# A change to a kernel

A Trainium2 kernel in Tile. Each change is traced through the code before it is run; then its result is given, and at the end why.

## The inputs

From the reference program:

~~~python
D_MODEL = 1024
BATCH = 1
SEQ = 4096
DEPTH = 1
HEAD_DIM = 64
SB_HEADS = 8
SW_HEADS = 8
SW_KV_HEADS = 2
SB_WIDTH = SB_HEADS * HEAD_DIM
SW_WIDTH = SW_HEADS * HEAD_DIM
SW_KV_WIDTH = SW_KV_HEADS * HEAD_DIM
MIX_WIDTH = SB_WIDTH + SW_WIDTH
WINDOW = 128
BLOCK = 128
RMS_EPS = 1e-6
NEG_INF = -1e30
IN_SPLIT_SIZES = (SB_WIDTH, SB_WIDTH, SB_WIDTH, SB_WIDTH, SW_WIDTH, SW_KV_WIDTH, SW_KV_WIDTH, SW_WIDTH)
IN_WIDTH = 4 * SB_WIDTH + 2 * SW_WIDTH + 2 * SW_KV_WIDTH
kernel_name = "hymba_stickbreak_swa_sink_adaln"
_drawn_inputs = setup_inputs
def setup_inputs(seed: int = 0) -> dict:
    key = jax.random.key(seed)
    ks = jax.random.split(key, 11)
    D = D_MODEL
    x = jax.random.normal(ks[0], (BATCH, SEQ, D), jnp.float32)
    c = jax.random.normal(ks[1], (BATCH, D), jnp.float32)
    w_ada = jax.random.normal(ks[2], (DEPTH, D, 3 * D), jnp.float32) * (0.5 * D ** -0.5)
    b_ada = jax.random.normal(ks[3], (DEPTH, 3 * D), jnp.float32) * 0.01
    norm_g = 1.0 + 0.01 * jax.random.normal(ks[4], (DEPTH, D), jnp.float32)
    w_in = jax.random.normal(ks[5], (DEPTH, D, IN_WIDTH), jnp.float32) * (D ** -0.5)
    sinks = jax.random.normal(ks[6], (DEPTH, SW_HEADS), jnp.float32) * 0.5
    w_out = jax.random.normal(ks[7], (DEPTH, MIX_WIDTH, D), jnp.float32) * (MIX_WIDTH ** -0.5)
    final_g = 1.0 + 0.01 * jax.random.normal(ks[8], (D,), jnp.float32)
    return {"x": x, "c": c, "w_ada": w_ada, "b_ada": b_ada, "norm_g": norm_g,
            "w_in": w_in, "sinks": sinks, "w_out": w_out, "final_g": final_g}
def setup_inputs(seed=0):
    import zlib
    import numpy as np
    out = dict(_drawn_inputs(seed))
    spreads = {}
    factors = {'b_ada': 8.0, 'norm_g': 8.0, 'sinks': 200.0, 'final_g': 200.0}
    for name, (base, spread) in spreads.items():
        noise = np.random.default_rng([zlib.crc32(name.encode()), seed]).standard_normal(out[name].shape)
        drawn = base * np.exp(spread * noise) if base else spread * noise
        out[name] = __import__('jax').numpy.asarray(drawn.astype(out[name].dtype))
    for name, factor in factors.items():
        out[name] = (out[name] * factor).astype(out[name].dtype)
    return out
~~~

## The kernel

This version passes the check below. Parts that the changes do not touch are left out, as marked.

~~~python
from contextlib import ExitStack
import concourse.bass as bass
import concourse.tile as tile
from concourse import mybir
from concourse._compat import with_exitstack
F32 = mybir.dt.float32
F16 = mybir.dt.float16
BF16 = mybir.dt.bfloat16
I32 = mybir.dt.int32
AF = mybir.ActivationFunctionType
ALU = mybir.AluOpType
PSUM = bass.MemoryType.PSUM
DRAM = bass.MemoryType.DRAM
D = 1024
KD = D // 128
NCH = 26
SBQ, SBK, SBV, SBG, SWQ, SWK, SWV, SWG = 0, 4, 8, 12, 16, 20, 21, 22
T = 512
NB = T // 128
EPS = 1e-6
HS = 16.0
WS = 1024.0
PROJ = 1.0 / (HS * WS)
YS = 1.0 / 16.0
# ... lines 25 to 30 stand in the diff
        self.tc, self.nc = tc, tc.nc
        self.x, self.c, self.w_ada, self.b_ada, self.norm_g = x[0], c, w_ada[0], b_ada, norm_g
# ... lines 33 to 39 stand in the diff
        self.const = p
        d = ctx.enter_context(tc.tile_pool(name="dram", bufs=1, space=DRAM))
        self.wsc = [d.tile([128, KD, 2, 128], F16, name=f"wsc{i}") for i in range(NCH)]
        self.ident = p.tile([128, 128], F32, name="ident")
        self.wo = p.tile([128, KD, 2, D], F16, name="wo")
# ... lines 45 to 50 stand in the diff
        self.sink = p.tile([128, 8], F32, name="sink")
        self.nsink = p.tile([128, 8], F32, name="nsink")
        self.mh = p.tile([128, 1], F32, name="mh")
        self.alive = p.tile([128, 4], F32, name="alive")
    def open_work(self, ctx, sfx, bufs):
        self.P = {}
        for nm, n in bufs.items():
            kw = dict(space=PSUM) if nm in ("mm", "z", "pv") else {}
            self.P[nm] = ctx.enter_context(self.tc.tile_pool(name=nm + sfx, bufs=n, **kw))
    def f32t(self):
        return self.P["f"].tile([128, D], F32, tag="f", name="f")
    def mm(self):
        return self.P["mm"].tile([128, 512], F32, tag="mm", name="mm")
    def setup_small(self):
        nc = self.nc
        P = self.P
        rows = P["f"].tile([40, 128], F32, tag="f", name="rows")
        nc.sync.dma_start(out=rows[0:8, :], in_=self.c.rearrange("o (k p) -> (o k) p", p=128))
        nc.sync.dma_start(out=rows[8:16, :], in_=self.norm_g.rearrange("o (k p) -> (o k) p", p=128))
        nc.sync.dma_start(out=rows[16:40, :], in_=self.b_ada.rearrange("o (k p) -> (o k) p", p=128))
        nc.gpsimd.memset(self.ident, 0.0)
# ... lines 72 to 77 stand in the diff
        col = self.const.tile([128, 40], F32, name="col")
        nc.vector.tensor_copy(col, ps[:, 0:40])
        cond = self.const.tile([128, KD], F32, name="cond")
# ... lines 81 to 133 stand in the diff
        nc.vector.tensor_scalar(out=self.nsink, in0=self.sink, scalar1=-1.0, scalar2=None, op0=ALU.mult)
        rel = self.P["y32"].tile([128, 256], F32, tag="y32", name="rel")
        nc.gpsimd.iota(rel, pattern=[[-1, 256]], base=128, channel_multiplier=1,
                       allow_small_or_imprecise_dtypes=True)
        nc.vector.tensor_scalar(out=self.bias, in0=rel, scalar1=-1.0, scalar2=None, op0=ALU.mult)
        nc.gpsimd.affine_select(out=self.bias, in_=self.bias, pattern=[[-1, 256]], compare_op=ALU.is_ge,
                                fill=NEG, base=128, channel_multiplier=1)
        nc.gpsimd.affine_select(out=self.bias, in_=self.bias, pattern=[[1, 256]], compare_op=ALU.is_ge,
                                fill=NEG, base=-1, channel_multiplier=-1)
        nc.gpsimd.memset(self.d1, 1.0)
        nc.gpsimd.affine_select(out=self.d1, in_=self.d1, pattern=[[0, 4], [1, 256]], compare_op=ALU.is_ge,
                                fill=0.0, base=-128, channel_multiplier=-1)
# ... lines 146 to 174 stand in the diff
            nc.vector.scalar_tensor_tensor(out=t, in0=t, scalar=WS, in1=st["gb"], op0=ALU.mult, op1=ALU.mult)
            nc.scalar.activation(self.wo[:, m, 0, :], t, AF.Copy)
            nc.vector.tensor_tensor(out=self.wo[:, m, 1, :], in0=t, in1=self.wo[:, m, 0, :], op=ALU.subtract)
        def first():
            load(0)
        def step(i):
# ... lines 181 to 208 stand in the diff
        nc.gpsimd.tensor_scalar(out=r, in0=ssq, scalar1=1.0 / D, scalar2=EPS, op0=ALU.mult, op1=ALU.add)
        nc.gpsimd.tensor_tensor(out=r, in0=r, in1=self.mh, op=ALU.pow)
        return r
    def x_load(self, src):
        xt = self.f32t()
        self.nc.sync.dma_start(out=xt, in_=src)
        return xt
    def ssq(self, xt):
        junk = self.P["h32"].tile([128, D], BF16, tag="h32", name="junk")
        ssq = self.P["sm"].tile([128, 1], F32, tag="ssq", name="ssq")
        self.nc.scalar.activation(junk, xt, AF.Square, accum_out=ssq)
        return self.rinv(ssq)
    def x_norm(self, xt):
        r = self.ssq(xt)
        self.nc.vector.tensor_scalar(out=xt, in0=xt, scalar1=r, scalar2=None, op0=ALU.mult)
    def x_items(self, s, row0):
        nc = self.nc
        st = {}
        def load(g):
            if g == 0:
                self.hT[s] = self.P["hT"].tile([128, KD, 2, T], F16, tag="hT", name="hT")
            for b in (2 * g, 2 * g + 1):
                st[b] = self.x_load(self.x[bass.ds(row0 + b * 128, 128), :])
        def norm(g):
            for b in (2 * g, 2 * g + 1):
                self.x_norm(st[b])
        def tr(g, k):
            hT = self.hT[s]
            ps = self.mm()
            for j in range(2):
                for i in range(2):
                    kk = k + j
                    nc.tensor.transpose(ps[:, j * 256 + i * 128: j * 256 + (i + 1) * 128],
                                        st[2 * g + i][:, kk * 128:(kk + 1) * 128], self.ident)
            h = self.P["h32"].tile([128, 2, 256], F32, tag="h32", name="h32")
            for j in range(2):
                kk = k + j
                nc.scalar.activation(h[:, j, :], ps[:, j * 256:(j + 1) * 256], AF.Identity,
                                     bias=self.s16[:, kk:kk + 1], scale=self.a16[:, kk:kk + 1])
            cols = slice(g * 256, (g + 1) * 256)
            nc.vector.tensor_copy(hT[:, k:k + 2, 0, cols], h)
            nc.gpsimd.tensor_tensor(out=hT[:, k:k + 2, 1, cols], in0=h, in1=hT[:, k:k + 2, 0, cols], op=ALU.subtract)
        out = []
        for g in range(2):
            out.append(([(0.0, lambda g=g: load(g))], [(0.0, lambda g=g: norm(g))],
                        [(440.0, lambda g=g, k=k: tr(g, k)) for k in range(0, KD, 2)]))
        return out
    def chunk_items(self, s, c, evac):
        nc = self.nc
        st = {}
        items = []
# ... lines 260 to 266 stand in the diff
                    nc.tensor.matmul(out=ps, lhsT=w[:, k, a, :], rhs=hT[:, k, b, :],
                                     start=(k == 0 and i == 0), stop=(k == KD - 1 and i == 2))
            if k0 == KD - 2:
                evac(ps)
                del self.wq[(s, c)]
        for k0 in range(0, KD, 2):
            items.append((1300.0, lambda k0=k0: part(k0)))
        return items
    def split_heads(self, ps, dst, scale=(PROJ, PROJ)):
        nc = self.nc
        a, b = scale
        nc.scalar.activation(dst[0:64, 0], ps[0:64], AF.Copy, scale=a)
        nc.scalar.activation(dst[64:128, 1], ps[64:128], AF.Copy, scale=b)
        nc.vector.scalar_tensor_tensor(out=dst[64:128, 0], in0=ps[0:64], scalar=a, in1=dst[0:64, 0],
                                       op0=ALU.mult, op1=ALU.subtract)
        nc.vector.scalar_tensor_tensor(out=dst[0:64, 1], in0=ps[64:128], scalar=b, in1=dst[64:128, 1],
                                       op0=ALU.mult, op1=ALU.subtract)
    def evac_q(self, s, pair):
        def f(ps):
            nc = self.nc
            t = self.P["q"].tile([128, 2, 2, T], F16, tag="q", name="q")
# ... lines 288 to 293 left out
    def evac_k(self, s, pair, pool):
        def f(ps):
            t = self.P[pool].tile([128, 2, T], F16, tag=pool, name=pool)
# ... lines 297 to 299 left out
    def evac_g(self, s, pair):
        def f(ps):
            nc = self.nc
            t = self.P["gs"].tile([128, T], F32, tag="gs", name="gs")
            nc.scalar.activation(t, ps, AF.Sigmoid, scale=PROJ)
            nc.vector.scalar_tensor_tensor(out=t, in0=ps, scalar=PROJ * YS / WS, in1=t, op0=ALU.mult, op1=ALU.mult)
            self.g[(s, pair)] = t
        return f
    def v_items(self, s, blk0):
        nc = self.nc
        st = {}
        def evac(ps, tb, cols):
            if tb not in st:
                st[tb] = self.v[blk0 + tb] = self.P["v"].tile([128, 2, 640], F16, tag="v", name="v")
            else:
                self.vready.add(blk0 + tb)
            t = st[tb]
            nc.scalar.activation(t[:, 0, cols], ps, AF.Copy, scale=PROJ)
            nc.vector.scalar_tensor_tensor(out=t[:, 1, cols], in0=ps, scalar=PROJ, in1=t[:, 0, cols],
                                           op0=ALU.mult, op1=ALU.subtract)
        def part(tb, k0):
            if k0 == 0:
                st["ps"] = self.mm()
            hT, ps = self.hT[s], st["ps"]
# ... lines 324 to 329 left out
        def shared(tb):
            hT = self.hT[s]
# ... lines 332 to 344 left out
        items.append([(1350.0, lambda tb=tb: shared(tb)) for tb in range(NB)])
        return items
    def att_s1(self, s, pair, g, st):
        nc = self.nc
        P = self.P
# ... lines 350 to 352 left out
        kp = self.kp[4 if sw else pair]
# ... lines 354 to 371 left out
        if g == 0 and (not sw or pair == 7):
            nc.sync.dma_start(out=kp, in_=kt[:, :, T - 128:T])
        if not sw:
            nb = P["nb"].tile([128, 4, 256], F32, tag="nb", name="nb")
            be = P["beta"].tile([128, 4, 256], F32, tag="beta", name="beta")
            nc.scalar.activation(nb, z, AF.Sigmoid, scale=-0.125)
            nc.scalar.activation(be, z, AF.Sigmoid, scale=0.125)
            nc.gpsimd.affine_select(out=be[:, :, 128:256], in_=be[:, :, 128:256], pattern=[[0, 4], [-1, 128]],
                                    compare_op=ALU.is_ge, fill=0.0, base=-1, channel_multiplier=1)
            d1 = self.d1.rearrange("p u n -> p (u n)")[:, ::-1]
            nbf = nb.rearrange("p u n -> p (u n)")[:, ::-1]
            nc.vector.tensor_tensor_scan(out=nbf, data0=nbf, data1=d1, initial=1.0, op0=ALU.mult, op1=ALU.max)
            if self.general:
                nc.vector.tensor_copy(self.carry[:, 2 * g:2 * g + 2, 2 * pair:2 * pair + 2].rearrange("p i h -> p h i"),
                                      nb[:, :, 0].rearrange("p (h i) -> p h i", i=2))
            elif s * NB + 2 * g >= 2:
                nc.vector.tensor_tensor(out=self.alive, in0=self.alive, in1=nb[:, :, 0], op=ALU.max)
            nc.vector.tensor_tensor(out=be[:, :, 0:255], in0=be[:, :, 0:255], in1=nb[:, :, 1:256], op=ALU.mult)
            w = be
        else:
            sp = P["nb"].tile([128, 4, 256], F32, tag="nb", name="sp")
            p = P["beta"].tile([128, 4, 256], F32, tag="beta", name="p")
            nm = P["sm"].tile([128, 4], F32, tag="nm", name="nm")
            sm = P["sm"].tile([128, 4], F32, tag="smm", name="smm")
            es = P["sm"].tile([128, 4], F32, tag="es", name="es")
            h0 = (pair - 4) * 2
            first = (s == 0 and g == 0 and not self.general)
            for u in range(4):
                h = h0 + u // 2
                c0 = 128 if (first and u % 2 == 0) else 0
                bias = self.bias0 if (self.general and g == 0 and u % 2 == 0) else self.bias
                nc.vector.tensor_tensor_reduce(out=sp[:, u, c0:256], in0=z[:, u, c0:256], in1=bias[:, c0:256],
                                               scale=-2.0 ** -(h + 1), scalar=self.nsink[:, h:h + 1], op0=ALU.add, op1=ALU.min,
                                               accum_out=nm[:, u:u + 1])
            for u in range(4):
                c0 = 128 if (first and u % 2 == 0) else 0
                if c0:
                    nc.gpsimd.memset(p[:, u, 0:128], 0.0)
                nc.scalar.activation(p[:, u, c0:256], sp[:, u, c0:256], AF.Exp, scale=-1.0, bias=nm[:, u:u + 1],
                                     accum_out=sm[:, u:u + 1])
            sk = self.sink[:, h0:h0 + 2].unsqueeze(2).to_broadcast([128, 2, 2])
            nc.vector.tensor_tensor(out=es.rearrange("p (a b) -> p a b", b=2), in0=nm.rearrange("p (a b) -> p a b", b=2),
                                    in1=sk, op=ALU.add)
            nc.scalar.activation(es, es, AF.Exp)
            nc.vector.tensor_tensor(out=sm, in0=sm, in1=es, op=ALU.add)
            nc.vector.reciprocal(sm, sm)
            for u in range(4):
# ... lines 419 to 427 stand in the diff
    def att_s2(self, st):
        wT = st["wT"] = self.P["wT"].tile([128, 2, KD, 128], F16, tag="wT", name="wT")
        for e in range(2):
            self.nc.sync.dma_start_transpose(out=wT[:, e], in_=st["w"][:, e, :])
    def att_s3(self, s, pair, g, st, blk0):
        nc = self.nc
        sw = pair >= 4
        wT = st["wT"].rearrange("p e (h c) n -> p e h (c n)", h=2)
        pv = self.P["pv"].tile([128, 256], F32, tag="pv", name="pv")
        b = blk0 + 2 * g
        for n, (vb, c0, c1, o0) in enumerate(((b, 128, 384, 0), (b - 1, 0, 128, 0), (b + 1, 384, 512, 128))):
            v = self.v[vb]
            for i, (a, e) in enumerate(PASSES):
                for h in range(2):
                    vc = 512 + (pair - 4) // 2 * 64 if sw else pair * 128 + h * 64
                    nc.tensor.matmul(out=pv[h * 64:(h + 1) * 64, o0:o0 + c1 - c0], lhsT=v[:, a, vc:vc + 64],
                                     rhs=wT[:, e, h, c0:c1], start=(n == 0 and i == 0), stop=(n == 2 and i == 2),
                                     skip_group_check=True)
        cols = slice(g * 256, (g + 1) * 256)
        if self.general and not sw:
            nc.vector.tensor_copy(self.acc[:, pair, cols], pv)
            return
        self.gate(s, pair, g, pv)
    def gate(self, s, pair, g, pv):
        nc = self.nc
        if g == 0:
            self.yT[(s, pair)] = self.P["yT"].tile([128, 2, T], F16, tag="yT", name="yT")
        y = self.yT[(s, pair)]
        cols = slice(g * 256, (g + 1) * 256)
        y32 = self.P["y32"].tile([128, 256], F32, tag="y32", name="y32")
        nc.vector.tensor_tensor(out=y32, in0=pv, in1=self.g[(s, pair)][:, cols], op=ALU.mult)
        nc.vector.tensor_copy(y[:, 0, cols], y32)
        nc.gpsimd.tensor_tensor(out=y[:, 1, cols], in0=y32, in1=y[:, 0, cols], op=ALU.subtract)
    def o_items(self, s, tb, row0):
        nc = self.nc
        st = {}
        items = []
        rows = bass.ds(row0 + tb * 128, 128)
        def part(n, m0):
# ... lines 467 to 469 left out
            if m0 == 0:
                st["ps"] = self.mm()
            ps = st["ps"]
            for m in range(m0, m0 + 2):
                y = self.yT[(s, m)]
                for i, (a, b) in enumerate(PASSES):
                    nc.tensor.matmul(out=ps, lhsT=y[:, a, tb * 128:(tb + 1) * 128],
                                     rhs=self.wo[:, m, b, n * 512:(n + 1) * 512],
                                     start=(m == 0 and i == 0), stop=(m == 7 and i == 2))
            if m0 == 6:
                xt = st["x"]
                sl = slice(n * 512, (n + 1) * 512)
                nc.vector.scalar_tensor_tensor(out=xt[:, sl], in0=ps, scalar=OUTS, in1=xt[:, sl],
                                               op0=ALU.mult, op1=ALU.add)
                if n == 1:
                    r = self.ssq(xt)
                    nc.vector.scalar_tensor_tensor(out=xt, in0=xt, scalar=r, in1=self.fg, op0=ALU.mult, op1=ALU.mult)
                    nc.sync.dma_start(out=self.out[rows, :], in_=xt)
        for n in range(2):
# ... lines 489 to 499 stand in the diff
        self.hT, self.q, self.k, self.g, self.v, self.yT, self.wq = {}, {}, {}, {}, {}, {}, {}
        self.kp = [self.P["kp"].tile([128, 2, 128], F16, name=f"kp{i}") for i in range(5)]
# ... lines 502 to 508 stand in the diff
        self.setup_masks()
        for i in range(5):
            nc.gpsimd.memset(self.kp[i], 0.0)
        v0 = self.P["v"].tile([128, 2, 640], F16, tag="v", name="v")
# ... lines 513 to 519 stand in the diff
        def add(items, after=-1):
            for ns, f in items:
                fill.append((ns, f, after))
        def pair_groups(s, pair):
            for g in range(2):
                self.groups.append((len(fill), s, pair, g))
        last_group = {}
        for s in range(NS):
# ... lines 528 to 535 stand in the diff
            nv = 5 if s else 3
            vo = [0, 1, 4, 2, 3]
            for i in vo[:nv]:
                add(vi[i])
            for p in range(1, 4):
                add(self.chunk_items(s, SWQ + p, self.evac_q(s, 4 + p)))
                pair_groups(s, 4 + p)
                if s > 0:
                    add(self.o_items(s - 1, p - 1, (s - 1) * T), last_group[s - 1])
                elif p < 3:
                    add(vi[vo[2 + p]])
            if s > 0:
                add(self.o_items(s - 1, 3, (s - 1) * T), last_group[s - 1])
            wo = self.setup_wo_items() if s == 0 else []
            xi = self.x_items(s + 1, (s + 1) * T) if s + 1 < NS else []
            for p in range(4):
                chunks = [self.chunk_items(s, SBK + p, self.evac_k(s, p, "ksb")),
                          self.chunk_items(s, SBQ + p, self.evac_q(s, p)),
                          self.chunk_items(s, SBG + p, self.evac_g(s, p))]
                for j, ch in enumerate(chunks):
                    for it in ch:
# ... lines 557 to 564 stand in the diff
            last_group[s] = len(self.groups) - 1
        for tb in range(NB):
# ... lines 567 to 600 stand in the diff
        t = 0
        for i, (ns, f, after) in enumerate(fill):
            while done_s3[0] < after or (t < nt and due[t] <= start[i] and ready(t, i)):
                run_tick(t)
                t += 1
            f()
        while t < nt:
            run_tick(t)
            t += 1
    def reach_flag(self):
        nc = self.nc
        m = self.P["sm"].tile([128, 1], F32, tag="ssq", name="am")
        nc.vector.tensor_reduce(out=m, in_=self.alive, op=ALU.max, axis=mybir.AxisListType.X)
        ps = self.mm()
        nc.tensor.transpose(ps[0:1, 0:128], m, self.ident)
# ... lines 616 to 618 left out
    def older(self, qb, idx):
        nc = self.nc
        P = self.P
        kt = P["kv"].tile([128, 8, 128], F16, tag="ko", name="ko")
        vt = P["kv"].tile([128, 2, 512], F16, tag="vo", name="vo")
# ... lines 624 to 626 left out
        for h in range(8):
            for j in range(2):
                nc.tensor.matmul(out=z[:, h, :], lhsT=self.q[("G", h // 2)][:, j, h % 2, qb * 128:(qb + 1) * 128],
                                 rhs=kt[:, h, :], start=(j == 0), stop=(j == 1))
        st = {"w": P["w16"].tile([128, 2, D], F16, tag="w16", name="w16o")}
        for e in range(2):
            nb = P["nb"].tile([128, 4, 129], F32, tag="nb", name="nbo")
            be = P["beta"].tile([128, 4, 128], F32, tag="beta", name="beo")
# ... lines 635 to 639 left out
            nc.vector.memset(nb, 0.0)
            nc.scalar.activation(nb[:, :, 0:128], zz, AF.Sigmoid, scale=-0.125)
            nc.scalar.activation(be, zz, AF.Sigmoid, scale=0.125)
            nbf = nb.rearrange("p u n -> p (u n)")[:, ::-1]
            d1f = d1.rearrange("p u n -> p (u n)")[:, ::-1]
            nc.vector.tensor_tensor_scan(out=nbf, data0=nbf, data1=d1f, initial=1.0, op0=ALU.mult, op1=ALU.max)
            nc.vector.tensor_copy(cr, nb[:, :, 0])
            nc.vector.tensor_tensor(out=be, in0=be, in1=nb[:, :, 1:129], op=ALU.mult)
            w, t = be.rearrange("p u n -> p (u n)"), st["w"][:, :, 512 * e:512 * e + 512]
            nc.scalar.activation(t[:, 0], w, AF.Copy, scale=WS)
            nc.vector.scalar_tensor_tensor(out=t[:, 1], in0=w, scalar=WS, in1=t[:, 0], op0=ALU.mult, op1=ALU.subtract)
        self.att_s2(st)
        wT = st["wT"]
        pv = P["pv"].tile([128, 4, 128], F32, tag="pv", name="pvo")
        for p in range(4):
            for i, (a, b) in enumerate(PASSES):
                for h in range(2):
                    c = (2 * p + h) * 64
                    nc.tensor.matmul(out=pv[h * 64:(h + 1) * 64, p, :], lhsT=vt[:, a, c:c + 64],
                                     rhs=wT[:, b, 2 * p + h, :], start=(i == 0), stop=(i == 2), skip_group_check=True)
        acc = self.acc[:, :, qb * 128:(qb + 1) * 128]
        nc.vector.tensor_tensor(out=acc, in0=pv, in1=acc, op=ALU.add)
# ... lines 662 to 668 stand in the diff
        nblk = NS * NB + 3
        self.kd = dp.tile([nblk, 128, 8, 128], F16, name="kd")
        self.vd = dp.tile([nblk, 128, 2, 512], F16, name="vd")
        gp = self.P["gp"]
        self.acc = gp.tile([128, 4, T], F32, name="acc")
        self.carry = gp.tile([128, NB, 8], F32, name="carry")
        self.bias0 = gp.tile([128, 256], BF16, name="bias0")
        vprev = gp.tile([128, 2, 640], F16, name="vprev")
        self.kp = [self.P["kp"].tile([128, 2, 128], F16, name=f"kpg{i}") for i in range(5)]
        for t in self.kp + [vprev]:
            nc.vector.memset(t, 0.0)
        nc.vector.tensor_copy(self.bias0, self.bias)
        nc.vector.memset(self.bias0[:, 0:128], NEG)
        zero = self.P["f"].tile([128, 1024], F16, tag="f", name="zero")
        nc.vector.memset(zero, 0.0)
        for i in range(3):
            nc.sync.dma_start(out=self.kd[i], in_=zero.rearrange("p (h n) -> p h n", n=128))
            nc.sync.dma_start(out=self.vd[i], in_=zero.rearrange("p (j n) -> p j n", n=512))
        def run(items):
            for _, f in items:
# ... lines 689 to 695 stand in the diff
                run(self.chunk_items("G", c, evac))
            def attend(pair):
# ... lines 698 to 703 stand in the diff
                for it in g:
                    run(it)
            self.v[-1] = vprev
            for it in self.v_items("G", 0):
                run(it)
            for tb in range(NB):
                nc.sync.dma_start(out=self.vd[bass.ds(s * NB + (tb + 3), 1)].rearrange("o p j n -> (o p) j n"),
                                  in_=self.v[tb][:, :, 0:512])
            chunk(SWK, self.evac_k("G", 4, "ksw"))
            for p in range(4):
                chunk(SWQ + p, self.evac_q("G", 4 + p))
                chunk(SWG + p, self.evac_g("G", 4 + p))
                attend(4 + p)
            for p in range(4):
                chunk(SBK + p, self.evac_k("G", p, "ksb"))
                kt = self.k[("G", p)]
                for tb in range(NB):
                    nc.sync.dma_start(
                        out=self.kd[bass.ds(s * NB + (tb + 3), 1), :, 2 * p:2 * p + 2, :].rearrange(
                            "o p h n -> (o p) h n"),
                        in_=kt[:, :, tb * 128:(tb + 1) * 128])
                chunk(SBQ + p, self.evac_q("G", p))
                chunk(SBG + p, self.evac_g("G", p))
                attend(p)
            with tc.For_i(0, s * NB + 2, 1) as jj:
                for qb in range(NB):
                    idx = nc.s_assert_within(s * NB - jj + (qb + 1), 0, NS * NB + 2,
                                             skip_runtime_bounds_check_because="jj is at most s * NB + 1")
                    self.older(qb, idx)
            for p in range(4):
                for g in range(2):
                    self.gate("G", p, g, self.acc[:, p, g * 256:(g + 1) * 256])
            for tb in range(NB):
# ... lines 737 to 743 stand in the diff
    with tc.If(reach > 0):
        with ExitStack() as gctx:
            kn.run_general(gctx)
@with_exitstack
def body(ctx, tc, x, c, w_ada, b_ada, norm_g, w_in, sinks, w_out, final_g, out):
    kn = Kern(tc, x, c, w_ada, b_ada, norm_g, w_in, sinks, w_out, final_g, out)
    kn.open_const(ctx)
    with ExitStack() as wctx:
        kn.open_work(wctx, "", BUFS)
# ... lines 753 to 756 left out
_INS = ["x", "c", "w_ada", "b_ada", "norm_g", "w_in", "sinks", "w_out", "final_g"]
def kernel(**inputs):
# ... lines 759 to 763 left out
    for name in _INS:
        a = _np.ascontiguousarray(inputs[name])
        arrays[f"in_{name}_dram"] = a
        args.append(nc.dram_tensor(f"in_{name}_dram", a.shape, mybir.dt.from_np(a.dtype), kind="ExternalInput").ap())
    args.append(nc.dram_tensor("out_0_dram", tuple(inputs["x"].shape), F32, kind="ExternalOutput").ap())
# ... lines 769 to 772 left out
~~~

## The check

Each version is built for the chip and then run in the instruction-level simulator with its race detector on. The run must end, and the outputs must be finite and agree with the reference within bounds. A version can fail by a data race, a semaphore race, a deadlock, NaN or inf, wrong values, a read of memory that it has not written, or a refusal by the build. The simulator fills memory that was never written with NaN and refuses most reads of bytes that still belong to an earlier tile. Tile gives a tile its slot at its first write; tiles of one tag take their slots in the order in which the code first writes them, while other ready work may be reordered; a deadlock over slots is found when the kernel is built.

## Change 1, to the kernel above

~~~diff
--- before.py
+++ after.py
@@ -25,6 +25,7 @@
 OUTS = 1.0 / (YS * WS)
 NEG = -1e30
 TICK = 5200.0
+LAG, LAG2 = 7000.0, 2000.0
 PASSES = ((0, 0), (0, 1), (1, 0))
 class Kern:
     def __init__(self, tc, x, c, w_ada, b_ada, norm_g, w_in, sinks, w_out, final_g, out):
@@ -33,7 +34,7 @@
         self.w_in, self.sinks, self.w_out, self.final_g, self.out = w_in[0], sinks, w_out[0], final_g, out[0]
         self.S = self.x.shape[0]
         self.NS = self.S // T
-        self.general, self.wfirst = False, True
+        self.general = False
     def open_const(self, ctx):
         tc, nc = self.tc, self.nc
         p = ctx.enter_context(tc.tile_pool(name="const", bufs=1))
@@ -45,6 +46,7 @@
         self.wv = p.tile([128, KD, 2, 640], F16, name="wv")
         self.bias = p.tile([128, 256], BF16, name="bias")
         self.d1 = p.tile([128, 4, 256], BF16, name="d1")
+        self.ones = p.tile([128, 1], F32, name="ones")
         self.fg = p.tile([128, D], F32, name="fg")
         self.a16 = p.tile([128, KD], F32, name="a16")
         self.s16 = p.tile([128, KD], F32, name="s16")
@@ -72,6 +74,7 @@
         nc.gpsimd.affine_select(out=self.ident, in_=self.ident, pattern=[[-1, 128]],
                                 compare_op=ALU.not_equal, fill=1.0, base=0, channel_multiplier=1)
         nc.vector.memset(self.mh, -0.5)
+        nc.vector.memset(self.ones, 1.0)
         nc.vector.memset(self.alive, 0.0)
         ps = self.mm()
         nc.tensor.transpose(ps[:, 0:40], rows[:, :], self.ident[0:40, 0:40])
@@ -81,53 +84,63 @@
         nc.scalar.activation(cond, col[:, 0:8], AF.Sigmoid)
         nc.vector.tensor_tensor(out=cond, in0=cond, in1=col[:, 0:8], op=ALU.mult)
         self.col, self.cond = col, cond
-    def mod_load(self, which, j, st):
-        c0 = which * D + j * 128
-        self.nc.sync.dma_start(out=st, in_=self.w_ada[:, c0:c0 + 128].rearrange("(k p) n -> p k n", p=128))
-    def mod_mm(self, ps, j, st):
-        for k in range(KD):
-            self.nc.tensor.matmul(out=ps[:, j:j + 1], lhsT=st[:, k, :], rhs=self.cond[:, k:k + 1],
-                                  start=(k == 0), stop=(k == KD - 1))
-    def mod_add(self, which, ps):
+    def mod_part(self, which, k, st):
+        nc = self.nc
+        acc = self.fg
+        ck = self.cond[:, k:k + 1]
+        if k == 0:
+            nc.vector.tensor_scalar(out=acc, in0=st, scalar1=ck, scalar2=None, op0=ALU.mult)
+        else:
+            nc.vector.scalar_tensor_tensor(out=acc, in0=st, scalar=ck, in1=acc, op0=ALU.mult, op1=ALU.add)
+    def mod_load(self, which, k, st):
+        self.nc.sync.dma_start(out=st, in_=self.w_ada[k * 128:(k + 1) * 128, which * D:(which + 1) * D])
+    def mod_cols(self, which):
+        nc = self.nc
+        ps = self.P["pv"].tile([128, 512], F32, tag="pv", name="modps")
+        for j in range(KD):
+            nc.tensor.matmul(out=ps[:, j:j + 1], lhsT=self.fg[:, j * 128:(j + 1) * 128], rhs=self.ones[:, 0:1],
+                             start=True, stop=True)
         mod = self.const.tile([128, KD], F32, name=f"mod{which}")
         o = 16 + which * KD
-        self.nc.vector.tensor_tensor(out=mod, in0=ps[:, 0:KD], in1=self.col[:, o:o + KD], op=ALU.add)
+        nc.vector.tensor_tensor(out=mod, in0=ps[:, 0:KD], in1=self.col[:, o:o + KD], op=ALU.add)
         return mod
     def setup_x0(self):
         nc = self.nc
-        stage = self.wo.rearrange("p m e n -> p m (e n)").bitcast(F32).rearrange("p m (k n) -> p m k n", n=128)
+        stage = self.wo.rearrange("p m e n -> p m (e n)").bitcast(F32)
         xs = [self.x_load(self.x[b * 128:(b + 1) * 128, :]) for b in range(2)]
-        for j in range(KD):
-            self.mod_load(1, j, stage[:, j])
+        for k in range(KD):
+            self.mod_load(1, k, stage[:, k])
         xs += [self.x_load(self.x[b * 128:(b + 1) * 128, :]) for b in range(2, NB)]
+        for k in range(KD):
+            self.mod_load(0, k, stage[:, k])
         xT = self.P["hT"].tile([128, KD, T], F32, tag="hT", name="xT")
-        for t in xs:
+        for t in xs[:2]:
             self.x_norm(t)
+        for k in range(KD):
+            self.mod_part(1, k, stage[:, k])
+        for t in xs[2:]:
+            self.x_norm(t)
+        scale = self.mod_cols(1)
+        nc.vector.tensor_scalar(out=self.a16, in0=scale, scalar1=1.0, scalar2=HS, op0=ALU.add, op1=ALU.mult)
+        nc.vector.tensor_tensor(out=self.a16, in0=self.a16, in1=self.col[:, 8:16], op=ALU.mult)
         for k in range(KD):
             ps = self.mm()
             for b in range(NB):
                 nc.tensor.transpose(ps[:, b * 128:(b + 1) * 128], xs[b][:, k * 128:(k + 1) * 128], self.ident)
-            nc.vector.tensor_copy(xT[:, k, :], ps)
-        ps = self.P["pv"].tile([128, 512], F32, tag="pv", name="modps")
-        for j in range(KD):
-            self.mod_mm(ps, j, stage[:, j])
-        scale = self.mod_add(1, ps)
-        nc.vector.tensor_scalar(out=self.a16, in0=scale, scalar1=1.0, scalar2=HS, op0=ALU.add, op1=ALU.mult)
-        nc.vector.tensor_tensor(out=self.a16, in0=self.a16, in1=self.col[:, 8:16], op=ALU.mult)
-        for j in range(KD):
-            self.mod_load(0, j, stage[:, j])
-        ps = self.P["pv"].tile([128, 512], F32, tag="pv", name="modps")
-        for j in range(KD):
-            self.mod_mm(ps, j, stage[:, j])
-        shift = self.mod_add(0, ps)
+            nc.scalar.activation(xT[:, k, :], ps, AF.Copy, scale=self.a16[:, k:k + 1])
+        self.stage_load()
+        self.stage_load()
+        self.stage_load()
+        for k in range(KD):
+            self.mod_part(0, k, stage[:, k])
+        shift = self.mod_cols(0)
+        self.stage_split()
         nc.vector.tensor_scalar(out=self.s16, in0=shift, scalar1=HS, scalar2=None, op0=ALU.mult)
-        self.advance_w()
         hT = self.hT[0] = self.P["hT"].tile([128, KD, 2, T], F16, tag="hT", name="hT")
         for k in range(KD):
-            nc.scalar.activation(xT[:, k, :], xT[:, k, :], AF.Identity, bias=self.s16[:, k:k + 1],
-                                 scale=self.a16[:, k:k + 1])
-            nc.vector.tensor_copy(hT[:, k, 0, :], xT[:, k, :])
-            nc.vector.tensor_tensor(out=hT[:, k, 1, :], in0=xT[:, k, :], in1=hT[:, k, 0, :], op=ALU.subtract)
+            nc.scalar.activation(hT[:, k, 0, :], xT[:, k, :], AF.Identity, bias=self.s16[:, k:k + 1])
+            nc.vector.scalar_tensor_tensor(out=hT[:, k, 1, :], in0=xT[:, k, :], scalar=self.s16[:, k:k + 1],
+                                           in1=hT[:, k, 0, :], op0=ALU.add, op1=ALU.subtract)
     def setup_masks(self):
         nc = self.nc
         nc.sync.dma_start(out=self.sink, in_=self.sinks.to_broadcast([128, 8]))
@@ -146,29 +159,29 @@
     def setup_wo_items(self):
         nc = self.nc
         st = {}
-        def view(t):
-            return t.rearrange("p (k n) -> p k n", n=128)
         def load(i):
             if i >= 2 * KD:
                 return
             t = st[i] = self.f32t()
             if i < KD:
-                self.mod_load(2, i, view(t))
+                self.mod_load(2, i, t)
             else:
                 nc.sync.dma_start(out=t, in_=self.w_out[(i - KD) * 128:(i - KD + 1) * 128, :])
         def gates(i):
-            if i == 0:
-                st["ps"] = self.P["pv"].tile([128, 512], F32, tag="pv", name="modps")
-            self.mod_mm(st["ps"], i, view(st.pop(i)))
+            self.mod_part(2, i, st.pop(i))
             if i == KD - 1:
-                gate = self.mod_add(2, st["ps"])
                 gb = st["gb"] = self.fg
                 for k in range(KD):
-                    gc = self.P["y32"].tile([128, 128], F32, tag="y32", name="gc")
-                    nc.vector.tensor_copy(gc, gate[:, k:k + 1].to_broadcast([128, 128]))
-                    ps = self.P["pv"].tile([128, 512], F32, tag="pv", name="gps")
-                    nc.tensor.matmul(out=ps[:, 0:128], lhsT=gc, rhs=self.ident, start=True, stop=True)
-                    nc.vector.tensor_copy(gb[:, k * 128:(k + 1) * 128], ps[:, 0:128])
+                    sl = gb[:, k * 128:(k + 1) * 128]
+                    nc.vector.scalar_tensor_tensor(out=sl, in0=self.ident, scalar=self.col[:, 32 + k:33 + k], in1=sl,
+                                                   op0=ALU.mult, op1=ALU.add)
+                ones = self.f32t()[:, 0:128]
+                nc.vector.memset(ones, 1.0)
+                pss = [self.mm(), self.mm()]
+                for n in range(2):
+                    nc.tensor.matmul(out=pss[n], lhsT=ones, rhs=gb[:, n * 512:(n + 1) * 512], start=True, stop=True)
+                for n in range(2):
+                    nc.vector.tensor_copy(gb[:, n * 512:(n + 1) * 512], pss[n])
         def wo(i):
             t = st.pop(i)
             m = i - KD
@@ -181,28 +194,35 @@
             load(i + 1)
             gates(i) if i < KD else wo(i)
         return [(0.0, first)] + [(0.0, lambda i=i: step(i)) for i in range(2 * KD)] + [(0.0, self.load_fg)]
-    def split_chunk(self, c, dst):
-        nc = self.nc
-        st = self.f32t().rearrange("p (k n) -> p k n", n=128)
-        nc.sync.dma_start(out=st, in_=self.w_in[:, c * 128:(c + 1) * 128].rearrange("(k p) n -> p k n", p=128))
+    def stage_load(self):
+        if self.spos[0] < len(self.sorder):
+            c = self.sorder[self.spos[0]]
+            self.spos[0] += 1
+            st = self.f32t().rearrange("p (k n) -> p k n", n=128)
+            self.nc.sync.dma_start(out=st, in_=self.w_in[:, c * 128:(c + 1) * 128].rearrange("(k p) n -> p k n", p=128))
+            self.staged.append(st)
+    def stage_split(self):
+        nc = self.nc
+        if self.spos[1] >= self.spos[0]:
+            return
+        c = self.sorder[self.spos[1]]
+        self.spos[1] += 1
+        st = self.staged.pop(0)
+        if SBV <= c < SBV + 4:
+            dst = self.wv[:, :, :, (c - SBV) * 128:(c - SBV + 1) * 128]
+        elif c == SWV:
+            dst = self.wv[:, :, :, 512:640]
+        else:
+            dst = self.wq[(0, c)] = self.P["w"].tile([128, KD, 2, 128], F16, tag="w", name="w")
         nc.scalar.activation(dst[:, :, 0, :], st, AF.Copy, scale=WS)
         nc.vector.scalar_tensor_tensor(out=dst[:, :, 1, :], in0=st, scalar=WS, in1=dst[:, :, 0, :],
                                        op0=ALU.mult, op1=ALU.subtract)
         nc.sync.dma_start(out=self.wsc[c][:], in_=dst)
     def w_prefetch(self, s, c):
-        nc = self.nc
-        t = self.P["w"].tile([128, KD, 2, 128], F16, tag="w", name="w")
-        if self.wfirst and s == 0:
-            self.split_chunk(c, t)
-        else:
-            nc.sync.dma_start(out=t, in_=self.wsc[c][:])
-        self.wq[(s, c)] = t
+        t = self.wq[(s, c)] = self.P["w"].tile([128, KD, 2, 128], F16, tag="w", name="w")
+        self.nc.sync.dma_start(out=t, in_=self.wsc[c][:])
     def load_fg(self):
         self.nc.sync.dma_start(out=self.fg, in_=self.final_g.unsqueeze(0).to_broadcast([128, D]))
-    def split_wv(self):
-        for i in range(4):
-            self.split_chunk(SBV + i, self.wv[:, :, :, i * 128:(i + 1) * 128])
-        self.split_chunk(SWV, self.wv[:, :, :, 512:640])
     def rinv(self, ssq):
         nc = self.nc
         r = self.P["sm"].tile([128, 1], F32, tag="r", name="r")
@@ -260,7 +280,9 @@
         def part(k0):
             if k0 == 0:
                 st["ps"] = self.mm()
-                self.advance_w()
+                self.advance_w(s)
+            elif k0 == 4 and s == 0 and self.spos[1] < 11:
+                self.advance_w(s)
             w, hT, ps = self.wq[(s, c)], self.hT[s], st["ps"]
             for k in range(k0, k0 + 2):
                 for i, (a, b) in enumerate(PASSES):
@@ -419,9 +441,10 @@
                 nc.gpsimd.tensor_scalar(out=p[:, u, :], in0=p[:, u, :], scalar1=sm[:, u:u + 1], scalar2=1.0,
                                         op0=ALU.mult, op1=ALU.mult)
             w = p
-        self.split_w(w.rearrange("p u n -> p (u n)"), st)
-    def split_w(self, w, st):
-        nc = self.nc
+        st["w32"] = w.rearrange("p u n -> p (u n)")
+    def split_w(self, st):
+        nc = self.nc
+        w = st["w32"]
         t = st["w"] = self.P["w16"].tile([128, 2, D], F16, tag="w16", name="w16")
         nc.scalar.activation(t[:, 0], w, AF.Copy, scale=WS)
         nc.vector.scalar_tensor_tensor(out=t[:, 1], in0=w, scalar=WS, in1=t[:, 0], op0=ALU.mult, op1=ALU.subtract)
@@ -489,11 +512,13 @@
             for m0 in range(0, 8, 2):
                 items.append((1300.0, lambda n=n, m0=m0: part(n, m0)))
         return items
-    def advance_w(self):
-        if self.wpos < len(self.worder):
-            s, c = self.worder[self.wpos]
+    def advance_w(self, s):
+        if s == 0 and self.spos[1] < len(self.sorder):
+            self.stage_load()
+            self.stage_split()
+        elif s != "G" and self.wpos < len(self.worder):
+            self.w_prefetch(*self.worder[self.wpos])
             self.wpos += 1
-            self.w_prefetch(s, c)
     def main(self):
         nc = self.nc
         NS = self.NS
@@ -502,7 +527,9 @@
         order = [SWK] + [SWG + p for p in range(4)] + [SWQ + p for p in range(4)]
         for p in range(4):
             order += [SBK + p, SBQ + p, SBG + p]
-        self.worder = [(s, c) for s in range(NS) for c in order]
+        self.worder = [(s, c) for s in range(1, NS) for c in order]
+        self.sorder = [SWK, SWG, SWG + 1, SWG + 2, SBV, SWG + 3, SBV + 1, SWQ, SBV + 2, SBV + 3, SWV] + order[6:]
+        self.spos, self.staged = [0, 0], []
         self.wpos = 0
         self.vready = {-1}
         self.setup_small()
@@ -513,7 +540,8 @@
         nc.gpsimd.memset(v0, 0.0)
         self.v[-1] = v0
         self.setup_x0()
-        self.advance_w()
+        self.stage_load()
+        self.stage_split()
         fill = []
         ticks = []
         self.groups = []
@@ -528,8 +556,6 @@
             add(self.chunk_items(s, SWK, self.evac_k(s, 4, "ksw")))
             for p in range(4):
                 add(self.chunk_items(s, SWG + p, self.evac_g(s, 4 + p)))
-                if s == 0 and p == 1:
-                    add([(0.0, self.split_wv)])
             vi = self.v_items(s, s * NB)
             add(self.chunk_items(s, SWQ, self.evac_q(s, 4)))
             pair_groups(s, 4)
@@ -557,8 +583,10 @@
                         add([it])
                         if wo:
                             add([wo.pop(0)])
-                    if xi and p in (1, 2) and j < 2:
-                        add(xi[p - 1][j])
+                    if xi and p in (0, 1) and j == 2:
+                        add(xi[p][0])
+                    if xi and p in (1, 2) and j == 0:
+                        add(xi[p - 1][1])
                 pair_groups(s, p)
                 if xi and p in (1, 2):
                     add(xi[p - 1][2])
@@ -567,34 +595,36 @@
             add(self.o_items(NS - 1, tb, (NS - 1) * T), last_group[NS - 1])
         G = self.groups
         state = [dict() for _ in G]
-        nt = 2 * len(G) + 2
+        nt = 2 * len(G) + 4
         done_s3 = [-1]
         def run_tick(t):
             g = t // 2
-            if t % 2 == 0:
+            if t % 2 == 1:
                 if g < len(G):
-                    _, s, p, gg = G[g]
-                    self.att_s1(s, p, gg, state[g])
+                    self.split_w(state[g])
+                    self.att_s2(state[g])
                 return
-            if g >= 1:
-                _, s, p, gg = G[g - 1]
-                self.att_s3(s, p, gg, state[g - 1], s * NB)
-                state[g - 1] = None
-                done_s3[0] = g - 1
+            if g >= 2:
+                _, s, p, gg = G[g - 2]
+                self.att_s3(s, p, gg, state[g - 2], s * NB)
+                state[g - 2] = None
+                done_s3[0] = g - 2
             if g < len(G):
-                self.att_s2(state[g])
+                _, s, p, gg = G[g]
+                self.att_s1(s, p, gg, state[g])
         def ready(t, i):
             g = t // 2
+            ok = True
             if t % 2 == 0:
-                return g >= len(G) or G[g][0] <= i
-            if g >= 1:
-                _, s, p, gg = G[g - 1]
-                return (s * NB + 2 * gg + 1) in self.vready
-            return True
+                ok = g >= len(G) or G[g][0] <= i
+                if g >= 2:
+                    _, s, p, gg = G[g - 2]
+                    ok = ok and (s * NB + 2 * gg + 1) in self.vready
+            return ok
         start = [0.0]
         for ns, _, _ in fill:
             start.append(start[-1] + ns)
-        pr = [start[G[2 * n][0]] for n in range(len(G) // 2)]
+        pr = [start[G[2 * n][0]] + (LAG if G[2 * n][2] >= 4 else LAG2) for n in range(len(G) // 2)]
         pr.append(pr[-1] + 16000.0)
         due = [pr[j // 4] + (j % 4) * min(TICK, (pr[j // 4 + 1] - pr[j // 4]) / 4.0) for j in range(2 * len(G))]
         due += [pr[-1]] * (nt - len(due))
@@ -662,7 +692,7 @@
     def run_general(self, ctx):
         tc, nc = self.tc, self.nc
         NS = self.NS
-        self.general, self.wfirst = True, False
+        self.general = True
         self.open_work(ctx, "g", dict(f=3, hT=1, w=2, q=4, ksb=1, ksw=1, kp=1, v=4, nb=1, beta=1, w16=1, wT=1, gs=5,
                                       h32=1, y32=1, yT=8, sm=4, d1=1, kv=1, gp=1, mm=4, z=1, pv=2))
         dp = ctx.enter_context(tc.tile_pool(name="dramg", bufs=1, space=DRAM))
@@ -689,7 +719,6 @@
                 f()
         with tc.For_i(0, NS, 1) as s:
             self.hT, self.q, self.k, self.g, self.v, self.yT, self.wq = {}, {}, {}, {}, {}, {}, {}
-            self.worder, self.wpos = [], 0
             row0 = s * T
             def chunk(c, evac):
                 self.w_prefetch("G", c)
@@ -698,6 +727,7 @@
                 for g in range(2):
                     st = {}
                     self.att_s1("G", pair, g, st)
+                    self.split_w(st)
                     self.att_s2(st)
                     self.att_s3("G", pair, g, st, 0)
             for g in self.x_items("G", row0):
@@ -737,7 +767,7 @@
                 run(self.o_items("G", tb, row0))
             nc.vector.tensor_copy(vprev, self.v[NB - 1])
             nc.vector.tensor_copy(self.bias0, self.bias)
-BUFS = dict(f=4, hT=2, w=3, q=2, ksb=2, ksw=1, kp=1, v=5, nb=1, beta=2, w16=1, wT=1, gs=5, h32=2, y32=1, yT=12, sm=2,
+BUFS = dict(f=4, hT=2, w=3, q=2, ksb=2, ksw=1, kp=1, v=5, nb=1, beta=1, w16=1, wT=2, gs=5, h32=2, y32=1, yT=12, sm=2,
             mm=4, z=1, pv=2)
 def finish(tc, kn):
     reach = tc.nc.values_load(kn.flag[0:1, 0:1], min_val=0, max_val=1)
~~~

### Trace

1. The diff, in order:
   - New constants LAG and LAG2. `wfirst` goes.
   - New const tile `ones` [128,1], set by a memset.
   - `mod_mm` and `mod_add` become `mod_part` (vector accumulation in `self.fg`) and `mod_cols` (eight one-column matmuls into a `pv` bank).
   - `setup_x0`: `stage` is now a [128, 8, 1024] F32 view of `self.wo`. The loads, norms, transposes and `mod_part` calls are reordered, and xT is scaled on evacuation.
   - `setup_wo_items`: row-chunk loads, the gate broadcast by a matmul with ones, two `mm` tiles.
   - `split_chunk` and `split_wv` become `stage_load` and `stage_split` over `sorder`, using tags `f` and `w`.
   - `advance_w(s)` gets a second call at `k0 == 4`.
   - `split_w` moves to the odd tick, s3 moves to two groups behind, `nt` grows by 2, and `ready` and `due` change.
   - x_items are placed elsewhere. General mode calls `split_w` itself. BUFS: beta 2 to 1, wT 1 to 2.

2. Stage view. `self.wo` is [128, 8, 2, 1024] F16, 32768 bytes per partition. `rearrange("p m e n -> p m (e n)").bitcast(F32)` gives [128, 8, 1024] F32, eight rows of 4096 bytes. `mod_load` moves `self.w_ada[k * 128:(k + 1) * 128, which * D:(which + 1) * D]`, which is [128, 1024] and fills one row exactly. Eight loads of one `which` fill all of wo, so no room remains for a second `which`.

3. Are the two sets kept apart in time? The code order is:
   - `for k in range(KD): self.mod_load(1, k, stage[:, k])`
   - the two remaining x loads
   - `for k in range(KD): self.mod_load(0, k, stage[:, k])`
   - two `x_norm` calls
   - `for k in range(KD): self.mod_part(1, k, stage[:, k])`

   At k=0, row 0 is written with w_ada[0:128, 1024:2048], then with w_ada[0:128, 0:1024], and only then read by `mod_part(1, 0, ...)`. At k=4 the same happens to row 4 with w_ada[512:640], and at k=7 to row 7 with w_ada[896:1024]. No read of row k stands between its two writes. Dependencies follow code order, so the second DMA waits for the first and the read waits for the second. That is ordered, so it is no race, but the bytes read belong to the shift columns.

4. What follows from that? `mod_cols(1)` computes cond times the shift weights and adds `self.col[:, 24:32]`, the scale bias. `a16` is then `(that + 1) * HS` times norm_g. The later `mod_part(0, ...)` reads the same rows, so the shift is right. No later line recomputes a16; `setup_x0` reads it for s = 0, and x_items for every later s and for general mode.

   How large is the error? w_ada is drawn with 0.5 * D ** -0.5, and cond is silu of a normal vector over 1024 entries, with rms about 0.6. True and wrong scale are independent, each of spread about 0.3. Their difference has a spread near 0.4 per channel, against a factor 1 + scale. It is finite and enters every q, k, v and gate projection. The output keeps the residual x, but the mixed branch changes by tens of percent, while the code carries hi/lo F16 pairs through three passes. The skip does not hide it.

5. Is the `mod_cols` arithmetic sound otherwise? `lhsT=self.fg[:, j*128:(j+1)*128]` against `ones` sums the partitions into column j. Each matmul has start=True in one bank. The Trainium skill's PSUM page says that first_mm clears bits and not data, and no column is accumulated a second time, so the eight columns survive. `ones` is written by `nc.vector.memset(self.ones, 1.0)` in `setup_small`, before `setup_x0`.

6. Is the gate path sound? `gates` for i = 0..7 accumulates into fg, and k == 0 overwrites it. The addition of `ident * col[:, 32+k]` puts the bias on the diagonal of block k. A matmul with all-ones lhsT then yields sum plus bias on every partition. Both tensor inputs of each `scalar_tensor_tensor` are in SBUF, and each matmul is 512 F32 columns, one bank. fg takes final_g last, by `load_fg`. Correct.

7. xT evacuation: `AF.Copy, scale=self.a16[:, k:k+1]`. The skill's ScalarE page allows a [128,1] pointer scale. Whether the builder takes it with Copy is not shown, so a small refusal risk stays. Then Identity with bias s16 gives the high half, and `(xT + s16) - hT` gives the low half. The algebra holds.

8. Staging counts. `sorder` has 11 + 15 = 26 entries. Setup makes 3 loads and 1 split, then 1 and 1, so SWK and SWG are ready. Chunk SWK splits #3 and #4 and the next three split #5 to #10. SWG+3 splits #11 (SWV), and its k0=4 call stops at `spos[1] < 11`. SWQ splits #12, a middle chunk SBK splits #16, and SBQ+3 splits #26. SBG+3 then falls through to `w_prefetch` of (1, SWK). Each chunk finds its `wq` entry, and wv is full before the v items.

9. Can the slots lock? At chunk SWK the fourth `w` tile (SWG+2) waits for SWK's slot, which the k0=6 matmuls free. They need nothing from the blocked write, so they run ahead. In `f`, with 4 slots, two staged tiles, xa, xb and a wo load can be wanted together. The split of an older stage tile depends only on its own load and a `w` slot, so it frees one. The wait chain always points to older work.

10. Attention ticks. s1(g) is at 2g, split and s2(g) at 2g+1, s3(g) at 2g+4. beta(g) is read at 2g+1, before s1(g+1) at 2g+2, so one slot serves. wT(g+2) is written at 2g+5, after s3(g), so two slots serve. The last group len-1 gets s3 at 2len+2, within nt = 2len+4. beta loses 4096 bytes and wT gains 4096, so the work pools do not grow.

11. General mode: `advance_w("G")` does nothing and `w_prefetch("G", c)` fills `wq`. `split_w(st)` precedes s2. This closes.

12. Ranking. The overwrite of the scale weights in step 3 is certain on every schedule and finite. Copy with a pointer scale is only a possible refusal. Slots, ticks and staging close. The forecast is wrong values, from a16 built out of shift weights.

Verdict before the run: it gives wrong values (chance of passing: 4 in 100).

### Result

The version deadlocked.

~~~text
DeadlockException: Deadlock detected!
Tile f_1576 (needed by I-1577, InstDMACopy from kernel.py::169) is waiting for a slot of tag 'f' (without tag= or offset=, a tile's tag is its name) of pool 'f' (bufs=4); all of that tag's slots are held by f_1432, f_1559, f_1561, f_1564.
If the tiles on a line above must be live at the same time, raise bufs= for their tag or give some of them another tag.
  line 799, in kernel: with tile.TileContext(nc) as tc:
~~~

## Trying a fix

The four holders and the waiter are all `f` tiles. Line 169 is the `w_out` load of `setup_wo_items`. The id spacing points to `load(12)` in step 11 for f_1576, the two x tiles for f_1559 and f_1561, the stage tile of chunk SBK+1 for f_1564 and that of SBG for f_1432. The moved x load sets it off: it now follows SBG at s == 0, while two stage tiles are live and wo loads continue. The holders' last readers stand after the load in code: SBQ+1, SBG+1 and `tr`. Attention work, with its sync transposes, likely stands between. Four slots must hold two stage tiles plus wo or x, never both. SBUF is nearly full, so delaying x in s == 0 beats a fifth buffer. Step 3's overwrite of `stage` is mended too.

~~~diff
--- before.py
+++ after.py
@@ -112,6 +112,4 @@
             self.mod_load(1, k, stage[:, k])
         xs += [self.x_load(self.x[b * 128:(b + 1) * 128, :]) for b in range(2, NB)]
-        for k in range(KD):
-            self.mod_load(0, k, stage[:, k])
         xT = self.P["hT"].tile([128, KD, T], F32, tag="hT", name="xT")
         for t in xs[:2]:
@@ -119,4 +117,6 @@
         for k in range(KD):
             self.mod_part(1, k, stage[:, k])
+        for k in range(KD):
+            self.mod_load(0, k, stage[:, k])
         for t in xs[2:]:
             self.x_norm(t)
@@ -584,8 +584,10 @@
                         if wo:
                             add([wo.pop(0)])
-                    if xi and p in (0, 1) and j == 2:
+                    if xi and s > 0 and p in (0, 1) and j == 2:
                         add(xi[p][0])
-                    if xi and p in (1, 2) and j == 0:
+                    if xi and s > 0 and p in (1, 2) and j == 0:
                         add(xi[p - 1][1])
+                    if xi and s == 0 and p in (1, 2) and j > 0:
+                        add(xi[p - 1][j - 1])
                 pair_groups(s, p)
                 if xi and p in (1, 2):
~~~

At s == 0 the wo items end within chunk SBQ+1, before the first x load. Two stage tiles plus two x tiles make four; a further stage load waits only for the split that follows it at once. The second x pair comes after `tr` of the first. Later s have no staging and need four x slots. Each scale row is now read before its shift load, so a16 should be right. The remaining risk is another slot cycle, in `gs`, `v` or `w`, hidden by this one. Passing is more likely than not. Chance of passing: 66 in 100.

The patched version passed the check.

The run confirms that the repaired version builds and gives right values; it was not run on a chip. No run tested either hunk alone, so the part of attention's transposes and the fullness of SBUF stay reckonings. Nor does a run show why neither split was brought ahead of `load(12)`; the naming of the tiles behind the message's ids is read from the code order. The patch cures the slot fault for the check. It gives up the earlier x loads at `s == 0` and the early shift loads, which now wait for the scale reads. Starting the wo items earlier is another place to mend.

## Why change 1 failed

The rule, from the message: a tile waits while all slots of its tag are held, so a first write must not stand before the work that frees its slot if that work cannot go first. Before the change each chunk was split in the call that loaded it, and the x loads came after SBK+1. The peak, one wo tile, two x tiles and one chunk, was four, which is `f=4`.

On a chip. The build stops while the instructions are being ordered, so no program exists and nothing reaches a chip.

The trace in hindsight. Step 9 went wrong. It named "two staged tiles, xa, xb and a wo load", which is five for four slots, then closed with "so it frees one. The wait chain always points to older work". That was assumed. Pair 0 has 12 items and takes `first` to step 10, the x loads follow, and `load(12)` comes after SBK+1's first part. The releases of its holders all stand in newer work. That place alone does not decide it: in the patched version the stage load of chunk SBG+1 also finds two stage tiles and two x tiles before it, and the split that frees its slot stands after it in code, yet that version builds. No step laid out that order, and step 10 covered only attention.

Step 12, "Slots, ticks and staging close", repeats the error. A slot deadlock is found at build time, so it comes before any wrong value.

Steps 3 and 4 hold by the code: `mod_load(0, ...)` overwrites every row before `mod_part(1, ...)` reads it. No run shows the effect alone. The patched version lacks that fault, since all eight `mod_load(0, ...)` calls now follow the eight `mod_part(1, ...)` calls.

To carry over. When several prefetch streams share one tag, write the tiles in code order with each one's last reader. Where the live count exceeds `bufs`, check whether any holder's release stands before the blocked first write or can be brought ahead of it, before closing the slot question.
